# A change to a kernel

A Trainium2 kernel in raw Bass. Each change is traced through the code before it is run; then its result is given, and at the end why.

## The inputs

From the reference program:

~~~python
D_MODEL = 1024
BATCH = 1
SEQ = 512
DEPTH = 2
HEAD_DIM = 64
ATTN_W = D_MODEL // 2
N_Q_HEADS = ATTN_W // HEAD_DIM
N_KV_HEADS = N_Q_HEADS // 4
GQA_GROUP = N_Q_HEADS // N_KV_HEADS
KV_W = N_KV_HEADS * HEAD_DIM
CONV_W = D_MODEL // 4
CONV_HEADS = CONV_W // HEAD_DIM
CONV_K = 3
FFT_W = D_MODEL // 4
FFT_GROUP_DIM = 64
FFT_GROUPS = FFT_W // FFT_GROUP_DIM
MIX_W = ATTN_W + CONV_W + FFT_W
IN_SIZES = (ATTN_W, KV_W, KV_W, ATTN_W, CONV_W, CONV_W, CONV_W, CONV_W, FFT_W, FFT_W)
IN_W = sum(IN_SIZES)
GRID_W = 64
ROPE_THETA = 10000.0
ROPE_HALF = HEAD_DIM // 2
Q_BLOCK = 128
RMS_EPS = 1e-6
LN_EPS = 1e-5
DEEPNORM_ALPHA = (2 * DEPTH) ** 0.25
DEEPNORM_BETA = (8 * DEPTH) ** -0.25
ADA_SCALE = 0.1
N_EVEN = (DEPTH + 1) // 2
N_ODD = DEPTH // 2
D_FF = 2816
FFN_RES = 0.5
NORM_EPS = 1e-6
CHUNK = 64
CONV_W_2 = 4
GLA_HEADS = 4
GLA_DK = 64
GLA_DV = 128
GLA_LORA = 16
GLA_GATE_NORM = 16.0
GLA_QK = GLA_HEADS * GLA_DK
GLA_V = GLA_HEADS * GLA_DV
GDN_HEADS = 4
GDN_DK = 128
def setup_inputs(seed=0):
    out = dict(first_inputs(seed))
    for name, value in second_inputs(seed + 1).items():
        if name != "x":
            out[name + "_2"] = value
    return out
def setup_inputs(seed=0):
    import zlib
    import numpy as np
    out = dict(_drawn_inputs(seed))
    spreads = {}
    factors = {'b_ada': 4.133,
     'q_gain': 8.0,
     'k_gain': 8.0,
     'rwkv_a0_2': 3.509,
     'rwkv_k_k_2': 12.143,
     'rwkv_ln_w_2': 2.96,
     'rwkv_ln_b_2': 6.693,
     'lru_ba_2': 64.0,
     'lru_bx_2': 45.066,
     'lru_conv_b_2': 3.206}
    for name, (base, spread) in spreads.items():
        noise = np.random.default_rng([zlib.crc32(name.encode()), seed]).standard_normal(out[name].shape)
        drawn = base * np.exp(spread * noise) if base else spread * noise
        out[name] = __import__('jax').numpy.asarray(drawn.astype(out[name].dtype))
    for name, factor in factors.items():
        out[name] = (out[name] * factor).astype(out[name].dtype)
    return out
~~~

## The kernel

This version passes the check below. Parts that the changes do not touch are left out, as marked.

~~~python
from contextlib import ExitStack
import numpy as np
import concourse.bass as bass
from concourse import mybir
F32 = mybir.dt.float32
F32R = mybir.dt.float32r
ALU = mybir.AluOpType
ACT = mybir.ActivationFunctionType
AX_X = mybir.AxisListType.X
P = 128
D = 1024
T = 512
# ... lines 13 to 16 left out
CH = 64
# ... lines 18 to 26 left out
LEVELS = 6
# ... lines 28 to 77 left out
CSTS = [("ident", P), ("onesD", P), ("cos", T), ("sin", T), ("reset", T), ("incl", P), ("strict", P),
        *[(f"{m}c", CH) for m in ("ident", "incl", "strict", *[f"lev{b}" for b in range(LEVELS)])], ("hidec", CH), ("ones128", P), ("ones1", P),
# ... lines 80 to 93 left out
    def signal(step=None):
# ... lines 95 to 104 left out
def write_program(nc, known, x_in, w_k, w_d0, w_d1, w_shift, w_ada, c_in, vec_in, cst_in, small_in, dft_in, out):
    with ExitStack() as ctx:
# ... lines 107 to 122 left out
        GATE = sb("silu_gate", [P, 4, T])
# ... lines 124 to 128 left out
        STATE = sb("state", [P, 4 * P])
        NORM = sb("norm_columns", [P, 12])
        PS = [ctx.enter_context(nc.psum_tensor(f"bank{i}", [P, T], F32)) for i in range(8)]
# ... lines 132 to 148 left out
        pe_signal, pe_so_far, pe_done = step_counter("pe", sem("pe_steps"), known, seen)
        act_signal, act_so_far, act_done = step_counter("act", sem("act_steps"), known, seen)
        dve_signal, dve_so_far, dve_done = step_counter("dve", sem("dve_steps"), known, seen)
        def v(name, j=0):
            return VEC[:, VCOL[name] + j:VCOL[name] + j + 1]
        def cst(name, a=0, b=None):
            c, n = CCOL[name]
            return CST[:, c + a:c + (n if b is None else b)]
# ... lines 157 to 168 left out
        def col(tt, w=P):
# ... lines 170 to 205 left out
        for q, half in enumerate(HALVES):
            FFN_GROUPS += [("pair", q, p, w) for p in range(half) for w in range(2)]
# ... lines 208 to 231 left out
        LOWER, SCORE, STATE_KEPT = [tile(28), tile(29)], [tile(30), tile(31)], tile(27)
        DXS, DXT = [tile(25), tile(26)], [cst("cos"), cst("sin")]
        DNT, DNXS = [tile(9), tile(10)], [cst("sel"), STATE[:]]
# ... lines 235 to 247 left out
        KEYED = [tile(i) for i in (32, 33, 34, 35)]
        Z = [tile(40), tile(41), cst("sin"), cst("sel")]
        XS, XT = [tile(12), tile(22)], [tile(23), cst("cos")]
        NT, NXS = [GATE[:, 0, :], GATE[:, 1, :]], [GATE[:, 2, :], GATE[:, 3, :]]
# ... lines 252 to 254 left out
        def by_head(ap):
            return ap.rearrange("p (h c) -> p h c", c=CH)
        def mask_heads(name):
            return cst(name + "c").unsqueeze(1).broadcast_to([P, 8, CH])
# ... lines 259 to 330 left out
        def _(pe):
            def mm(o, lhsT, rhs, start=True, stop=True):
                return pe.matmul(o, lhsT, rhs, start=start, stop=stop, skip_group_check=True)
            def step(ins, *name):
                ins.then_inc(*pe_signal(name if len(name) > 1 else name[0]))
# ... lines 336 to 405 left out
            def spread(norm):
                pe.wait_ge(*dve_done("rstd", norm))
                for tt in range(TT):
                    ins = mm(PS[7][:, col(tt)], RSTD[:, 0, 4 + tt:5 + tt].broadcast_to([P, P]), cst("ident"))
# ... lines 410 to 415 left out
            def layer_norm(norm):
# ... lines 417 to 426 left out
                elif norm[0] == "ln":
# ... lines 428 to 439 left out
                    for tt in range(TT):
                        ins = mm(PS[6][:, col(tt)], NORM[:, 8 + tt:9 + tt].broadcast_to([P, P]), cst("ident"))
# ... lines 442 to 456 left out
            def token_major(name, t0, n, bank):
                for t in range(n):
                    pe.wait_ge(tile_copied, COPIED[name] + t0 + t + 1)
                    for tt in range(TT):
                        ins = pe.transpose(PS[bank + t][:, col(tt)], tile(t0 + t)[:, col(tt)], cst("ident"))
                    step(ins, "turn", name, t)
            def first_block(l):
# ... lines 464 to 503 left out
                def scores(p):
# ... lines 505 to 515 left out
                    step(ins, "score", l, p)
                def turn(p, s):
# ... lines 518 to 522 left out
                    for st in range(TT):
                        ins = pe.transpose(PS[4 + s][:, col(st)], probs(p, s)[:, col(st)], cst("ident"))
# ... lines 525 to 615 left out
            def ffn(f):
# ... lines 617 to 626 left out
                for q, half in enumerate(HALVES):
# ... lines 628 to 632 left out
                    for j in range(first, 2 * half):
# ... lines 634 to 640 left out
                    u0, n = UNIT0[f"down{f}{q}"], half // 2
                    for t in range(KT):
                        bank_free("down", q, t)
                        for part in range(2):
# ... lines 645 to 647 left out
                            for k in range(n):
# ... lines 649 to 651 left out
                                ins = product(o, wh[:, col(k)], wl[:, col(k)], HID[:, x, :], HID[:, 12 + x, :],
                                              x == 0, x == half - 1)
                            ins.then_inc(unit_used, 1)
                post_rms(f)
            def even_mixer():
# ... lines 657 to 675 left out
                def decay_inputs():
                    pe.wait_ge(*act_done("gate", 1))
                    pick = cst("ident", DA_ROW, DA_ROW + 64).rearrange("p (w x) -> p w x", w=2)[:, :, 0:4]
# ... lines 679 to 690 left out
                def turn_values(h):
# ... lines 692 to 694 left out
                    for tt in range(TT):
                        ins = pe.transpose(PS[5 + h % 2][:, col(tt)], tile(GV + h)[:, col(tt)], cst("ident"))
                    step(ins, "vtok", h)
                def turn_gla_keys():
                    for j in range(2):
                        pe.wait_ge(*dve_done("kdec", j))
                        for tt in range(TT):
                            ins = pe.transpose(PS[3 + j][:, col(tt)], tile(27 + j)[:, col(tt)], cst("ident"))
# ... lines 703 to 744 left out
                def turn_keys(h):
# ... lines 746 to 754 left out
                    for tt in range(TT):
                        ins = pe.transpose(bank[:, col(tt)], tile(DK + h)[:, col(tt)], cst("ident"))
# ... lines 757 to 765 left out
                def decay_rows(g):
# ... lines 767 to 769 left out
                    step(mm(PS[3 + g].rearrange("p (h c) -> p h c", c=CH), cst("ident"),
# ... lines 771 to 777 left out
                def spread_head(c, h):
                    for tt in range(TT):
                        ins = mm(PS[7][:, col(tt)], small(c)[:, 4 * tt + h:4 * tt + h + 1].broadcast_to([P, P]), cst("ident"))
# ... lines 781 to 801 left out
                                         tile(DK + h)[:, col(c, CH)], BIG[:, DK + h:DK + h + 5:4, col(c, CH)])
                        step(ins, "dkq", tt)
                def each_block():
                    for x in range(2):
# ... lines 806 to 830 stand in the diff
                        pe.wait_ge(*dve_done("dqk", h - 1))
                    else:
                        pe.wait_ge(*dve_done("glascaled", 2))
                    spread_head(C_EGC, h)
                def turn_delta_values(h):
                    pe.wait_ge(*(act_done("dvtok", h - 1) if h else dve_done("dqk", 3)))
                    pe.wait_ge(*act_done("dsilu", 8 + h))
                    for tt in range(TT):
                        ins = pe.transpose(PS[7][:, col(tt)], tile(DV + h)[:, col(tt)], cst("ident"))
# ... lines 840 to 849 left out
                        mm(PS[6][:, h * P + r:h * P + r + CH], STATE[:, col(h)], tile(DQ + h)[:, col(c, CH)],
                           start=(h == 0 and r == 0), stop=False)
                def solved(c):
                    tt, r = c // 2, slice(CH * (c % 2), CH * (c % 2) + CH)
# ... lines 854 to 861 stand in the diff
                    step(ins, "dx", c)
                def to_state(c):
                    tt, r = c // 2, slice(CH * (c % 2), CH * (c % 2) + CH)
                    pe.wait_ge(*act_done("dv", c))
# ... lines 866 to 873 left out
                def delta_squares(tt):
# ... lines 875 to 877 left out
                    for h in range(4):
                        at = 4 * tt + h
                        ins = mm(PS[3 if tt == 3 else 7][:, at:at + 1], DXS[tt % 2][:, col(h)], cst("ones128", 0, 1))
                    step(ins, "dms", tt)
                def delta_scale(tt):
# ... lines 883 to 885 left out
                    for h in range(4):
                        at = 4 * tt + h
                        ins = mm(ROW_BANK[tt][:, col(h)], small(C_RSTD)[:, at:at + 1].broadcast_to([P, P]), cst("ident"))
                    step(ins, "drows", tt)
                leading_units(u0, [dense_bank(name, j)[:] for j in range(LEAD)], name)
                for j in range(LEAD, U_SOLVE):
# ... lines 892 to 938 left out
                    elif j == 21:
                        gla_scale(2)
                    if j not in (15, 19):
                        part(j, 6 if j == 10 else 5 if j == 18 else 4, KT)
# ... lines 943 to 950 stand in the diff
                    nx(0, level)
                    nx(1, level)
                    if level % 2:
                        part(u, 4, 6)
# ... lines 955 to 1069 left out
            def rwkv():
# ... lines 1071 to 1082 left out
                def tokens(tt):
                    for q in TOKEN_ORDER[tt > 0]:
# ... lines 1085 to 1089 left out
                        for j in range(4):
                            ins = pe.transpose(PS[4 + q][:, col(j)], tile(base + j)[:, col(tt)], cst("ident"))
                        step(ins, "rtok", tt, q)
                def each_matrix():
                    for j in range(4):
                        for s in range(2):
                            for r in (0, CH):
                                yield j, s, r, hc(2 * j + s)
                def key_values(tt):
                    pe.wait_ge(*act_done("rtok", tt, 0))
                    pe.wait_ge(*dve_done("raak", tt))
# ... lines 1101 to 1132 stand in the diff
                    step(ins, "rw", tt)
                    if tt < 2:
                        pe.wait_ge(*act_done("rtok", 3, g))
                    else:
                        pe.wait_ge(*dve_done("ruc", 3))
                    for j, s, r, h in each_matrix():
                        ins = mm(PS[4 + g][r:r + CH, h], XT[g][r:r + CH, h], Z[tt][r:r + CH, h])
                    step(ins, "ru", tt)
# ... lines 1141 to 1146 left out
                    return ins
                def from_state(c):
                    if c == 0:
                        return
                    tt, r = c // 2, CH * (c % 2)
                    pe.wait_ge(*act_done("rw", tt))
                    pe.wait_ge(*dve_done("rstate", c - 1))
                    if c == 4:
                        pe.wait_ge(*act_done("ru", 3))
                    for j in range(4):
                        for s in range(2):
                            f = slice(CH * s, CH * s + CH)
                            ins = mm(PS[4 + s][r:r + CH, col(j, CH)], tile(24 + j)[f, col(c, CH)], STATE[f, col(j, CH)])
                    step(ins, "rws", c)
                    pe.wait_ge(*pe_done("ryc", c - 1))
# ... lines 1162 to 1168 left out
                def to_state(c):
                    tt, r = c // 2, CH * (c % 2)
                    pe.wait_ge(*(dve_done("ruc", c) if c else act_done("ru", 0)))
# ... lines 1172 to 1228 left out
                for tt in range(1, TT):
                    matrices(tt)
                    key_values(tt - 1)
                    tokens(tt)
# ... lines 1233 to 1240 stand in the diff
                        nx(a, level)
                        nx(b, level)
                        if together:
                            from_state(c)
# ... lines 1245 to 1302 left out
        def _(act):
            def a(o, i, func, *name, bias=0.0, scale=1.0, chain=True, accum=None):
                extra = {} if accum is None else {"accum_out": accum}
                ins = nc.scalar.activation(o, i, func, bias=bias, scale=scale, **extra)
                ins.then_inc(*act_signal((name if len(name) > 1 else name[0]) if name else None))
                if chain:
                    act.wait_ge(*act_so_far())
# ... lines 1310 to 1313 left out
            def kept_rstd(norm):
                act.wait_ge(*pe_done("spread", norm))
                a(RSTD[:, 1, :], PS[7][:], ACT.Copy, "rstd", norm, chain=False)
# ... lines 1317 to 1325 left out
            def shifted_squares(k, l):
                act.wait_ge(*dve_done("xs", ("pln", l), k))
# ... lines 1328 to 1337 left out
            def following_norm(l):
# ... lines 1339 to 1344 left out
                a(NORM[:, 8:12], PS[0][:, 0:T:P], ACT.Copy, "mean", norm, chain=False)
                a(NORM[:, 0:4], PS[0][:, 0:T:P], ACT.Square, "off", norm, chain=False)
                variance_root(norm)
            def high(u):
# ... lines 1349 to 1354 left out
                nc.scalar.activation(WH[:, u % SPLIT, 0:w], RING[:, u % SLOTS, 0:w], ACT.Copy).then_inc(unit_high, 1)
            def split_tiles(name, source, after=None):
                for k in range(KT):
                    act.wait_ge(*(after or dve_done("t", name, k)))
                    a(H[:, k, :], source(k), ACT.Copy, "t", name, k, chain=False)
            def project(name, dest=None, scale=None):
                u0, c0 = UNIT0[name], COPIED[name]
                for j in range(COUNT[name]):
                    if dest is not None:
# ... lines 1364 to 1368 left out
                        nc.scalar.activation(tile(dest + j), dense_bank(name, j)[:], ACT.Copy,
                                             scale=1.0 if scale is None else scale(j)).then_inc(tile_copied, 1)
                    high(u0 + j + SPLIT)
                    if name.startswith("firstout"):
                        l = int(name[8])
                        if j == 4:
                            act.wait_ge(*pe_done("mean4", ("pln", l)))
                            a(tile(18), PS[6][:], ACT.Copy, "mean4", ("pln", l), scale=2.0, chain=False)
# ... lines 1377 to 1393 left out
            def pre_norm(name, w, after):
                for k in range(KT):
                    act.wait_ge(*after(k))
                    a(H[:, k, :], X[:, k, :], ACT.Copy, "t", name, k, scale=v("nw", w * 8 + k), chain=False)
                    a(tile(k), X[:, k, :], ACT.Square, "sq", name, k, chain=False)
            def turned(name, t0, n, bank):
                for t in range(n):
                    act.wait_ge(*pe_done("turn", name, t))
                    a(tile(t0 + t), PS[bank + t][:], ACT.Copy, "turn", name, t, chain=False)
            def first_block(l):
# ... lines 1404 to 1413 left out
                for j in range(K0, FILLING):
                    evict(j, ACT.Copy)
# ... lines 1416 to 1421 left out
                def turned_probs(p, s):
# ... lines 1423 to 1425 left out
                    a(BIG[:, 24 + 4 * s:28 + 4 * s, col(p % 4)], by_tt(PS[4 + s][:]), ACT.Copy, "pT", l, p, s, chain=False)
                def ft(tt):
                    act.wait_ge(*pe_done("ft", l, tt))
                    a(tile(TURNED_BY_FT[tt]), PS[6 + tt][:], ACT.Copy, "ft", l, tt, chain=False)
                def high_of_output(k):
                    act.wait_ge(*(dve_done("yattn", l, k) if k < 4 else dve_done("conv", l, k - 4) if k < 6 else
                                  dve_done("four", l, k - 6)))
                    a(H[:, k, :], tile(Y_FIRST[k]), ACT.Copy, "t", f"firstout{l}", k, chain=False)
                for p in range(PAIRS + 1):
                    if p % 2 == 0 and 2 <= p <= 12:
                        if p == 2:
                            act.wait_ge(*dve_done("rope", l, 4))
                        evict(FILLING + p // 2 - 1, ACT.Copy)
                    if p == 12:
                        act.wait_ge(*dve_done("conv", l, 1))
                        act.wait_ge(*pe_done("fmix", l))
                        a(GATE[:, 2, :], PS[6][:], ACT.Copy, "fmix", l, chain=False)
# ... lines 1443 to 1462 left out
            def ffn(f):
                for q, half in enumerate(HALVES):
# ... lines 1465 to 1469 left out
                    for p in range(half):
# ... lines 1471 to 1478 left out
                        a(HID[:, p, :], GATE[:, 2 + p % 2, :], ACT.Copy, "hidden", f, q, p, chain=False)
                    if q == 1:
                        root_table()
                    for t in range(KT):
# ... lines 1483 to 1485 left out
                        if q == 0:
                            act.wait_ge(unit_used, down + 2 * t + 2)
                            a(tile(24 + t), ffn_bank("down", 0, t)[:], ACT.Copy, "downed", f, 0, t, chain=False)
# ... lines 1489 to 1493 left out
            def even_mixer():
# ... lines 1495 to 1522 left out
                def turned_values(h):
                    act.wait_ge(*pe_done("vtok", h))
                    a(tile(GV + h), PS[5 + h % 2][:], ACT.Copy, "vtok", h, chain=False)
                def turned_gla_keys():
                    for j in range(2):
                        act.wait_ge(*pe_done("kdT", j))
                        a(tile(25 + j), PS[3 + j][:], ACT.Copy, "kdT", j, chain=False)
                def first_tap(j):
# ... lines 1531 to 1534 left out
                    a(tile(y), tile(EVEN_TILE[j]), ACT.Copy, "tap", t, scale=v("gdnconv", 36 + t), chain=False)
# ... lines 1536 to 1541 left out
                def turned_keys(h):
# ... lines 1543 to 1546 left out
                    for tt in range(TT):
                        a(GATE[:, h, col(tt)], bank[:, col(tt)], ACT.Copy, *(("kdec", h) if tt == TT - 1 else ()),
                          scale=small(C_KDEC)[:, 4 * tt + h:4 * tt + h + 1], chain=False)
                def gla_output(h):
                    act.wait_ge(*pe_done("o", "gla", h))
# ... lines 1552 to 1559 stand in the diff
                        a(tile(DV + h)[:, col(tt)], PS[7][:, col(tt)], ACT.Copy, *(("dvtok", h) if tt == TT - 1 else ()),
                          scale=small(C_KLEN)[:, 4 * tt + h:4 * tt + h + 1], chain=False)
                def silu_of(j):
                    act.wait_ge(tile_copied, c0 + j + 1)
                    a(tile(EVEN_TILE[j]), tile(EVEN_TILE[j]), ACT.Silu, "silu", j, chain=False)
                def solved(c):
                    tt, r = c // 2, slice(CH * (c % 2), CH * (c % 2) + CH)
                    act.wait_ge(*pe_done("dx", c))
                    a(BIG[r, DV:DV + 4, col(tt)], by_tt(PS[4][r, :]), ACT.Copy, "dv", c, chain=False)
                def output(tt):
# ... lines 1570 to 1572 left out
                    a(DXS[tt % 2], PS[6][:], ACT.Square, chain=False)
                    a(BIG[:, DQ:DQ + 4, col(tt)], by_tt(PS[6][:]), ACT.Copy, "dsq", tt, chain=False)
# ... lines 1575 to 1612 left out
                    if j == 18:
                        for g in range(2):
                            act.wait_ge(*dve_done("fade0", g))
                            a(FADE[g], FADE[g], ACT.Exp, "fade", g, chain=False)
# ... lines 1617 to 1628 stand in the diff
                        high(u0 + j + SPLIT)
                        if level == 5:
                            turned_delta_values(3)
                        silu_of(j)
# ... lines 1633 to 1646 left out
                def split(k):
                    act.wait_ge(*(dve_done("y", k) if k < 4 else dve_done("dscaled", 3)))
                    a(H[:, k, :], tile(Y_MIX[0][k]), ACT.Copy, "t", "mixout0", k, chain=False)
# ... lines 1650 to 1660 left out
            def odd_projection():
# ... lines 1662 to 1688 left out
                for j in range(N_ODD):
# ... lines 1690 to 1704 left out
                    else:
# ... lines 1706 to 1709 left out
                        a(tile(SHIFTED[j]), raw(j), ACT.Copy, "kept", j, scale=KEPT[:, SHIFTED[j]:SHIFTED[j] + 1],
# ... lines 1711 to 1754 left out
            def rwkv():
                for tt in range(TT):
                    if tt:
# ... lines 1758 to 1760 left out
                        a(Z[tt - 1], PS[4][:], ACT.Copy, "rz", tt - 1, chain=False)
                    else:
                        act.wait_ge(*dve_done("bonus", 3))
                    for q in TOKEN_ORDER[tt > 0]:
                        base = TOKENS[q][1]
                        act.wait_ge(*pe_done("rtok", tt, q))
                        a(BIG[:, base:base + 4, col(tt)], by_tt(PS[4 + q][:]), ACT.Copy, "rtok", tt, q, chain=False)
# ... lines 1768 to 1770 left out
                act.wait_ge(*pe_done("rz", 3))
                a(Z[3], PS[4][:], ACT.Copy, "rz", 3, chain=False)
                def output(tt):
                    act.wait_ge(*pe_done("ryc", 2 * tt + 1))
                    a(BIG[:, 0:4, col(tt)], by_tt(PS[7][:]), ACT.Copy, "ry", tt, chain=False)
# ... lines 1776 to 1783 stand in the diff
                        act.wait_ge(*pe_done("rw", tt))
                        for odd in range(2):
                            a(BIG[:, 24:28, tt * P + CH * odd:tt * P + CH * odd + CH],
                              by_head(PS[2 * (tt % 2) + 1 - odd][:, 0:256]), ACT.Copy,
                              *(("rw", tt) if odd else ()), chain=False)
                        act.wait_ge(*pe_done("ru", tt))
                        a(Z[tt], PS[4 + tt % 2][:], ACT.Copy, "ru", tt, chain=False)
                def high_of_lru(k):
                    a(H[:, k, :], tile(Y_MIX[1][k]), ACT.Copy, "t", "mixout1", k, chain=False)
# ... lines 1793 to 1798 left out
                def high_of_output(tt):
                    act.wait_ge(*dve_done("rfinal", tt))
                    if tt < 3:
                        a(H[:, 4:8, col(tt)], BIG[:, 0:4, col(tt)], ACT.Copy, "ty", tt, chain=False)
                    else:
                        for j in range(4):
                            a(H[:, 4 + j, col(tt)], tile(j)[:, col(tt)], ACT.Copy, "t", "mixout1", 4 + j, chain=False)
# ... lines 1806 to 1826 left out
            for l in range(DEPTH):
                if l:
                    following_norm(l)
                else:
# ... lines 1831 to 1836 left out
                    for side in range(2):
                        act.wait_ge(*pe_done("modrow", side))
                        a(GATE[0:1, 2 + side, :], PS[side][0:1, :], ACT.Copy, "modrow", side, chain=False)
# ... lines 1840 to 1867 left out
        def _(dve):
            ve = nc.vector
            def d(ins, *name, chain=True, pair=False):
                ins.then_inc(*dve_signal((name if len(name) > 1 else name[0]) if name else None))
                steps, value = dve_so_far()
                if pair:
                    dve.wait_ge(steps, value - 1)
                elif chain:
                    dve.wait_ge(steps, value)
# ... lines 1877 to 1931 left out
            def residual_norm(l):
                norm = ("pln", l)
                d(ve.tensor_tensor(tile(15), X[:, 7, :], tile(18), ALU.subtract), "xs", norm, KT - 1)
# ... lines 1935 to 2048 left out
            def first_block(l):
# ... lines 2050 to 2108 left out
                for p in range(PAIRS + 1):
# ... lines 2110 to 2112 left out
                    if p < PAIRS:
                        dve.wait_ge(*pe_done("score", l, p))
# ... lines 2115 to 2146 left out
            def residual(l):
                norm = ("pln", l)
                def shifted(k):
                    d(ve.tensor_tensor(tile(8 + k), X[:, k, :], tile(18), ALU.subtract), "xs", norm, k, chain=False)
# ... lines 2151 to 2191 left out
            def ffn(f):
# ... lines 2193 to 2196 left out
                for q, half in enumerate(HALVES):
                    up, down = UNIT0[f"ffn{f}{q}"], UNIT0[f"down{f}{q}"]
                    for p in range(half):
# ... lines 2200 to 2226 left out
            def even_mixer():
# ... lines 2228 to 2262 left out
                def decay_rows():
                    for g in range(2):
                        d(ve.tensor_tensor(by_head(GC_ROWS[g]), two_tts(g, small(C_GC)), mask_heads("ident"), ALU.mult),
# ... lines 2266 to 2296 left out
                def fade_difference(g):
                    dve.wait_ge(*pe_done("gcrows", g))
                    d(ve.tensor_tensor(by_head(FADE[g]), by_head(PS[3 + g][:]), two_tts(g, small(C_GC)), ALU.subtract),
                      "fade0", g, chain=False)
                def fade_masked():
                    for g in range(2):
                        dve.wait_ge(*act_done("fade", g))
                        d(ve.tensor_tensor(by_head(FADE[g]), by_head(FADE[g]), two_tts(g, small(C_D)), ALU.mult), chain=(g == 1))
# ... lines 2305 to 2307 left out
                def key_products(tt):
                    dve.wait_ge(*pe_done("dkq", tt))
                    kq = PS[3 + tt].rearrange("p (h x c) -> p h x c", h=4, x=2)
                    at = slice(256 * (tt % 2), 256 * (tt % 2) + 256)
                    fade = by_head(FADE[tt // 2][:, at])
# ... lines 2313 to 2342 stand in the diff
                        d(ve.tensor_tensor(tile(x + h), tile(x + h), PS[7][:], ALU.mult), *(("dqk", h) if x == DQ else ()),
                          chain=False)
                def from_values(c):
                    tt, r = c // 2, slice(CH * (c % 2), CH * (c % 2) + CH)
# ... lines 2347 to 2382 left out
                for j in range(U_SOLVE):
# ... lines 2384 to 2417 left out
                        fade_masked()
                        query_lengths()
                        gla_scaled(0)
                    elif 20 <= j <= 21:
# ... lines 2422 to 2435 stand in the diff
                        scaled(U_SOLVE + level // 2)
                for c in range(NCH):
                    if c:
                        from_values(c)
# ... lines 2440 to 2613 left out
            def rwkv():
                dve.wait_ge(unit_used, UNIT0["mix1"] + N_ODD)
                for tt in range(TT):
# ... lines 2617 to 2629 left out
                    for s in range(2):
                        masked(by_head(GATE[:, tt, 256 * s:256 * s + 256]), 2 + s, 1, "strict", *(("raak", tt) if s else ()))
                    for s in range(2):
                        masked(by_head(KEYED[tt][:, 256 * s:256 * s + 256]), s, 1, "strict")
                    dve.wait_ge(*pe_done("rtok", tt, 2))
                    for s in range(2):
# ... lines 2636 to 2673 stand in the diff
                    tt, r = c // 2, slice(CH * (c % 2), CH * (c % 2) + CH)
                    dve.wait_ge(*act_done("ru", tt))
                    dve.wait_ge(*pe_done("rws", c))
                    for s in range(2):
                        z = Z[tt][r, 256 * s:256 * s + 256]
                        d(ve.tensor_tensor(z, z, PS[4 + s][r, 0:256], ALU.add), *(("ruc", c) if s else ()), chain=False)
                def new_state(c):
# ... lines 2681 to 2691 left out
                    if c < NCH - 2:
                        decay = STAT[:, 2, :].rearrange("p (j c) -> p j c", c=NCH)[:, :, c + 1:c + 2]
                        d(ve.tensor_tensor(by_head(STATE[:, 256:512]), by_head(STATE[:, 0:256]),
                                           decay.broadcast_to([P, 4, CH]), ALU.mult))
                low(UNIT0["mixout1"] + 3)
                for half in range(2):
# ... lines 2698 to 2716 stand in the diff
                      "h", "mixout1", k, chain=False)
                def group_norm(tt, stage):
                    y = BIG[:, 0:4, col(tt)]
                    if stage == 0:
# ... lines 2721 to 2803 left out
def _weights(a):
# ... lines 2805 to 2813 left out
    def ffn(i, j):
        at = 0
        for half, down in zip(HALVES, (down0, down1)):
            f = slice(at * P, (at + half) * P)
            g, u = _units(a["ffn_w_gate_2"][i, j][:, f]), _units(a["ffn_w_up_2"][i, j][:, f])
            k_units.append(np.stack([g, u], 1).reshape(2 * half, P, UNIT))
            w = a["ffn_w_down_2"][i, j][f].reshape(2, half // 2, P, KT, P)
            down.append(w.transpose(3, 0, 2, 1, 4).reshape(2 * KT, P, half // 2 * P))
            at += half
# ... lines 2823 to 2887 left out
def _constants():
# ... lines 2889 to 2893 left out
    half = 32
    inv_freq = (f32(1.0) / (f32(10000.0) ** (np.arange(0, half, 2, dtype=f32) / f32(half)))).astype(f32)
    row, column = np.arange(T) // 64, np.arange(T) % 64
    p = np.arange(P)
    position = np.where((p % 64 < half)[:, None], row, column).astype(f32)
# ... lines 2899 to 2909 left out
    put("ident", np.eye(P))
    put("incl", same & (query >= key))
    put("strict", same & (query > key))
    blocks = {name: out[0:CH, CCOL[name][0]:CCOL[name][0] + CH] for name in ("ident", "incl", "strict")}
# ... lines 2914 to 2920 stand in the diff
    put("onesD", 1.0 / D)
    put("ones128", 1.0 / P)
    put("ones1", 1.0)
    put("blk1", (key // 64 == query // 64))
# ... lines 2925 to 2973 left out
~~~

## The check

Each version is built for the chip and then run in the instruction-level simulator with its race detector on. The run must end, and the outputs must be finite and agree with the reference within bounds. A version can fail by a data race, a semaphore race, a deadlock, NaN or inf, wrong values, a read of memory that it has not written, or a refusal by the build. The simulator fills memory that was never written with NaN and refuses most reads of bytes that still belong to an earlier tile.

## Change 1, to the kernel above

~~~diff
--- before.py
+++ after.py
@@ -806,25 +806,23 @@
                         for h in range(4):
                             for r in (0, CH):
                                 yield r, dhead(x, h)
+                def to_sum(g):
+                    pe.wait_ge(*dve_done("dxt", g))
+                    pe.wait_ge(*dve_done("score", 3))
+                    for r in (0, CH):
+                        mm(PS[4 + 2 * g][r:r + CH, :], cst("identc")[r:r + CH, :], DXT[g][r:r + CH, :], stop=False)
                 def nx(g, b):
-                    if b:
-                        pe.wait_ge(*dve_done("dxs", g, b - 1))
-                    else:
-                        pe.wait_ge(*dve_done("dnT", g, 0))
-                        pe.wait_ge(*dve_done("score", 3))
+                    pe.wait_ge(*dve_done("dxs", g, b - 1))
                     for r, x in each_block():
-                        ins = mm(PS[3 + 2 * g][r:r + CH, x], DNT[g][r:r + CH, x],
-                                 DXS[g][r:r + CH, x] if b else cst("identc")[r:r + CH, :])
+                        ins = mm(PS[3 + 2 * g][r:r + CH, x], LOWER[g][r:r + CH, x], DXS[g][r:r + CH, x])
                     step(ins, "dnx", g, b)
                 def xnx(g, b):
-                    pe.wait_ge(*act_done("dnx", g, b))
-                    pe.wait_ge(*dve_done("dxt", g, b - 1))
-                    if b < LEVELS - 1:
-                        for r, x in each_block():
-                            ins = mm(PS[3 + 2 * g][r:r + CH, x], DXT[g][r:r + CH, x], DNXS[g][r:r + CH, x])
-                        step(ins, "dxs", g, b)
+                    pe.wait_ge(*dve_done("dnx", g, b))
+                    if b > 1:
+                        pe.wait_ge(*act_done("dxt", g, b - 1))
                     for r, x in each_block():
-                        ins = mm(PS[4 + 2 * g][r:r + CH, x], DNXS[g][r:r + CH, x], DXT[g][r:r + CH, x])
+                        ins = mm(PS[4 + 2 * g][r:r + CH, x], DNXS[g][r:r + CH, x], DXT[g][r:r + CH, x],
+                                 start=False, stop=(b == LEVELS - 1))
                     step(ins, "dxt", g, b)
                 def decay_query_key(h):
                     if h:
@@ -854,8 +852,8 @@
                     if c:
                         pe.wait_ge(*dve_done("dvv", c))
                     else:
-                        pe.wait_ge(*dve_done("dxt", 0, LEVELS - 1))
-                        pe.wait_ge(*dve_done("dxt", 1, LEVELS - 1))
+                        pe.wait_ge(*act_done("dxt", 0, LEVELS - 1))
+                        pe.wait_ge(*act_done("dxt", 1, LEVELS - 1))
                         pe.wait_ge(*act_done("dvtok", 3))
                     for h in range(4):
                         ins = mm(PS[4][r, col(h)], DXT[tt // 2][r, dhead(tt, h)], tile(DV + h)[r, col(tt)])
@@ -943,8 +941,8 @@
                     if j == LEAD:
                         rms_of(("pre", name), (tile(0), dve_done("sum", name)))
                 u = U_SOLVE
-                nx(0, 0)
-                nx(1, 0)
+                to_sum(0)
+                to_sum(1)
                 decay_query_key(0)
                 part(u, 0, 4)
                 for level in range(1, LEVELS):
@@ -1101,32 +1099,31 @@
                     for j, s, r, h in each_matrix():
                         ins = mm(PS[4][r:r + CH, h], GATE[r:r + CH, tt, h], token_head(8, tt, r, j, s))
                     step(ins, "rz", tt)
+                def to_sum(tt):
+                    g = tt % 2
+                    pe.wait_ge(*dve_done("xt", tt))
+                    if tt >= 2:
+                        pe.wait_ge(*act_done("rw", tt - 2))
+                    for r in (0, CH):
+                        mm(PS[2 * g + 1][r:r + CH, :], cst("identc")[r:r + CH, :], XT[g][r:r + CH, :], stop=False)
                 def nx(tt, b):
                     g = tt % 2
-                    if b:
-                        pe.wait_ge(*dve_done("xs", tt, b - 1))
-                    else:
-                        pe.wait_ge(*dve_done("nT", tt, 0))
-                        if tt >= 2:
-                            pe.wait_ge(*act_done("rw", tt - 2))
+                    pe.wait_ge(*dve_done("xs", tt, b - 1))
                     for j, s, r, h in each_matrix():
-                        ins = mm(PS[2 * g][r:r + CH, h], NT[g][r:r + CH, h],
-                                 XS[g][r:r + CH, h] if b else cst("identc")[r:r + CH, :])
+                        ins = mm(PS[2 * g][r:r + CH, h], KEYED[tt][r:r + CH, h], XS[g][r:r + CH, h])
                     step(ins, "nx", tt, b)
                 def xnx(tt, b):
                     g = tt % 2
-                    pe.wait_ge(*act_done("nx", tt, b))
-                    pe.wait_ge(*dve_done("xt", tt, b - 1))
-                    if b < LEVELS - 1:
-                        for j, s, r, h in each_matrix():
-                            ins = mm(PS[2 * g][r:r + CH, h], XT[g][r:r + CH, h], NXS[g][r:r + CH, h])
-                        step(ins, "xs", tt, b)
+                    pe.wait_ge(*dve_done("nx", tt, b))
+                    if b > 1:
+                        pe.wait_ge(*act_done("xt", tt, b - 1))
                     for j, s, r, h in each_matrix():
-                        ins = mm(PS[2 * g + 1][r:r + CH, h], NXS[g][r:r + CH, h], XT[g][r:r + CH, h])
+                        ins = mm(PS[2 * g + 1][r:r + CH, h], NXS[g][r:r + CH, h], XT[g][r:r + CH, h],
+                                 start=False, stop=(b == LEVELS - 1))
                     step(ins, "xt", tt, b)
                 def solve(tt):
                     g = tt % 2
-                    pe.wait_ge(*dve_done("xt", tt, LEVELS - 1))
+                    pe.wait_ge(*act_done("xt", tt, LEVELS - 1))
                     for j, s, r, h in each_matrix():
                         ins = mm(PS[2 * g + (r == 0)][CH * s:CH * s + CH, col(j, CH)], token_head(24, tt, r, j, s),
                                  XT[g][r:r + CH, h])
@@ -1233,8 +1230,8 @@
                 key_values(TT - 1)
                 for half in range(2):
                     a, b = 2 * half, 2 * half + 1
-                    nx(a, 0)
-                    nx(b, 0)
+                    to_sum(a)
+                    to_sum(b)
                     for level in range(1, LEVELS):
                         c = level - 1
                         together = half == 1 and c < 4
@@ -1552,8 +1549,8 @@
                     a(tile(GV + h), PS[3 + h][:], ACT.Copy, chain=False)
                     a(GSQ[h], PS[3 + h][:], ACT.Square, "glasq", h, chain=False)
                 def inverse_copy(g, level):
-                    act.wait_ge(*pe_done("dnx", g, level))
-                    a(DNXS[g], PS[3 + 2 * g][:], ACT.Copy, "dnx", g, level, chain=False)
+                    act.wait_ge(*(dve_done("dxs", g, level) if level < LEVELS - 1 else pe_done("dxt", g, level)))
+                    a(DXT[g], PS[4 + 2 * g][:], ACT.Copy, "dxt", g, level, chain=False)
                 def turned_delta_values(h):
                     act.wait_ge(*pe_done("dvtok", h))
                     for tt in range(TT):
@@ -1617,12 +1614,13 @@
                 silu_of(U_DZ)
                 silu_squares(U_DV + 3)
                 for level in range(1, LEVELS):
+                    if level == 5:
+                        turned_delta_values(1)
                     inverse_copy(0, level)
                     inverse_copy(1, level)
                     if level == 4:
                         turned_delta_values(0)
                     elif level == 5:
-                        turned_delta_values(1)
                         turned_delta_values(2)
                     if level % 2:
                         j = U_SOLVE + level // 2
@@ -1776,8 +1774,8 @@
                 for half in range(2):
                     for level in range(1, LEVELS):
                         for tt in (2 * half, 2 * half + 1):
-                            act.wait_ge(*pe_done("nx", tt, level))
-                            a(NXS[tt % 2], PS[2 * (tt % 2)][:], ACT.Copy, "nx", tt, level, chain=False)
+                            act.wait_ge(*(dve_done("xs", tt, level) if level < LEVELS - 1 else pe_done("xt", tt, level)))
+                            a(XT[tt % 2], PS[2 * (tt % 2) + 1][:], ACT.Copy, "xt", tt, level, chain=False)
                         if half == 1 and level in (3, 5):
                             output(level // 2 - 1)
                     for tt in (2 * half, 2 * half + 1):
@@ -2313,30 +2311,18 @@
                     d(stt(by_head(LOWER[tt // 2][:, at]), kq[:, :, 0, :], -1.0, fade, ALU.mult, ALU.mult), chain=False)
                     d(ve.tensor_tensor(by_head(SCORE[tt // 2][:, at]), kq[:, :, 1, :], fade, ALU.mult), "score", tt,
                       chain=(tt == 3))
-                def level_mask(g, b):
-                    d(ve.tensor_tensor(by_head(DNT[g]), by_head(LOWER[g]), mask_heads(f"lev{b}"), ALU.mult), "dnT", g, b,
-                      chain=(b == 0))
                 def start_inverse(g):
-                    level_mask(g, 0)
-                    d(ve.tensor_tensor(by_head(DXT[g]), by_head(DNT[g]), mask_heads("ident"), ALU.add), "dxt", g, 0, chain=False)
-                def first_level(g):
-                    dve.wait_ge(*pe_done("dnx", g, 0))
-                    dve.wait_ge(*dve_done("dxt", g, 0))
-                    level_mask(g, 1)
-                    d(ve.tensor_tensor(by_head(DXS[g]), by_head(PS[3 + 2 * g][:]), mask_heads("ident"), ALU.add), "dxs", g, 0,
-                      chain=False)
-                def next_mask(g, b):
+                    d(ve.tensor_tensor(by_head(DNT[g]), by_head(LOWER[g]), mask_heads("lev0"), ALU.mult))
+                    d(ve.tensor_tensor(by_head(DXT[g]), by_head(DNT[g]), mask_heads("ident"), ALU.add), "dxt", g)
+                    d(ve.transpose(DXS[g], DXT[g]), "dxs", g, 0, chain=False)
+                def masked_product(g, b):
+                    dve.wait_ge(*pe_done("dnx", g, b))
+                    d(ve.tensor_tensor(by_head(DNXS[g]), by_head(PS[3 + 2 * g][:]), mask_heads(f"lev{b}"), ALU.mult),
+                      "dnx", g, b, chain=False)
+                def turned_sum(g, b):
                     if b < LEVELS - 1:
-                        dve.wait_ge(*pe_done("dnx", g, b))
-                        level_mask(g, b + 1)
-                def update(g, b):
-                    if b < LEVELS - 1:
-                        dve.wait_ge(*pe_done("dxs", g, b))
-                        dve.wait_ge(*dve_done("dxs", g, b - 1))
-                        d(ve.tensor_tensor(DXS[g], DXS[g], PS[3 + 2 * g][:], ALU.add), "dxs", g, b, chain=False)
-                    dve.wait_ge(*pe_done("dxt", g, b))
-                    dve.wait_ge(*dve_done("dxt", g, b - 1))
-                    d(ve.tensor_tensor(DXT[g], DXT[g], PS[4 + 2 * g][:], ALU.add), "dxt", g, b, chain=False)
+                        dve.wait_ge(*pe_done("dxt", g, b))
+                        d(ve.transpose(DXS[g], PS[4 + 2 * g][:]), "dxs", g, b, chain=False)
                 def decayed(h):
                     dve.wait_ge(*pe_done("rows", C_EGC, h))
                     for x in (DK, DQ):
@@ -2422,14 +2408,12 @@
                         gla_scaled(j - 19)
                     if j - 1 in EVEN_CONV:
                         taps(j - 1)
-                first_level(0)
-                first_level(1)
                 decayed(0)
                 for level in range(1, LEVELS):
-                    next_mask(0, level)
-                    next_mask(1, level)
-                    update(0, level)
-                    update(1, level)
+                    masked_product(0, level)
+                    masked_product(1, level)
+                    turned_sum(0, level)
+                    turned_sum(1, level)
                     if level <= 3:
                         decayed(level)
                     if level % 2:
@@ -2636,38 +2620,24 @@
                         at = slice(tt * P + CH * s, tt * P + CH * s + CH)
                         masked(BIG[:, 28:32, at], s, 0, "incl")
                         masked(BIG[:, 4:8, at], 2 + s, 0, "incl", *(("rmasked", tt) if s else ()))
-                def level_mask(tt, b):
-                    g = tt % 2
-                    d(ve.tensor_tensor(by_head(NT[g]), by_head(KEYED[tt]), mask_heads(f"lev{b}"), ALU.mult), "nT", tt, b,
-                      chain=(b == 0))
                 def start_inverse(tt):
                     g = tt % 2
                     dve.wait_ge(*(pe_done("ru", tt - 2) if tt >= 2 else pe_done("rz", 3)))
                     if tt < 2:
                         dve.wait_ge(*dve_done("rmasked", 3))
-                    level_mask(tt, 0)
-                    d(ve.tensor_tensor(by_head(XT[g]), by_head(NT[g]), mask_heads("ident"), ALU.add), "xt", tt, 0,
-                      chain=False)
-                def first_level(tt):
+                    d(ve.tensor_tensor(by_head(NT[g]), by_head(KEYED[tt]), mask_heads("lev0"), ALU.mult))
+                    d(ve.tensor_tensor(by_head(XT[g]), by_head(NT[g]), mask_heads("ident"), ALU.add), "xt", tt)
+                    d(ve.transpose(XS[g], XT[g]), "xs", tt, 0, chain=False)
+                def masked_product(tt, b):
                     g = tt % 2
-                    dve.wait_ge(*pe_done("nx", tt, 0))
-                    dve.wait_ge(*dve_done("xt", tt, 0))
-                    level_mask(tt, 1)
-                    d(ve.tensor_tensor(by_head(XS[g]), by_head(PS[2 * g][:]), mask_heads("ident"), ALU.add), "xs", tt, 0,
-                      chain=False)
-                def next_mask(tt, b):
-                    if b < LEVELS - 1:
-                        dve.wait_ge(*pe_done("nx", tt, b))
-                        level_mask(tt, b + 1)
-                def update(tt, b):
+                    dve.wait_ge(*pe_done("nx", tt, b))
+                    d(ve.tensor_tensor(by_head(NXS[g]), by_head(PS[2 * g][:]), mask_heads(f"lev{b}"), ALU.mult),
+                      "nx", tt, b, chain=False)
+                def turned_sum(tt, b):
                     g = tt % 2
                     if b < LEVELS - 1:
-                        dve.wait_ge(*pe_done("xs", tt, b))
-                        dve.wait_ge(*dve_done("xs", tt, b - 1))
-                        d(ve.tensor_tensor(XS[g], XS[g], PS[2 * g][:], ALU.add), "xs", tt, b, chain=False)
-                    dve.wait_ge(*pe_done("xt", tt, b))
-                    dve.wait_ge(*dve_done("xt", tt, b - 1))
-                    d(ve.tensor_tensor(XT[g], XT[g], PS[2 * g + 1][:], ALU.add), "xt", tt, b, chain=False)
+                        dve.wait_ge(*pe_done("xt", tt, b))
+                        d(ve.transpose(XS[g], PS[2 * g + 1][:]), "xs", tt, b, chain=False)
                 def add_state(c):
                     if c == 0:
                         return
@@ -2698,19 +2668,17 @@
                     a, b = 2 * half, 2 * half + 1
                     start_inverse(a)
                     start_inverse(b)
-                    first_level(a)
-                    first_level(b)
                     for level in range(1, LEVELS):
                         c = level - 1
                         together = half == 1 and c < 4
-                        next_mask(a, level)
-                        next_mask(b, level)
+                        masked_product(a, level)
+                        masked_product(b, level)
                         if together:
                             add_state(c)
-                        update(a, level)
+                        turned_sum(a, level)
                         if together:
                             new_state(c)
-                        update(b, level)
+                        turned_sum(b, level)
                 def low_of_lru(k):
                     dve.wait_ge(*act_done("t", "mixout1", k))
                     d(ve.tensor_tensor(H[:, KT + k, :], tile(Y_MIX[1][k]), H[:, k, :].bitcast(F32), ALU.subtract),
@@ -2914,7 +2882,7 @@
     for b in range(LEVELS):
         w = 1 << b
         level = (key // (2 * w) == query // (2 * w)) & (key // w % 2 == 0) & (query // w % 2 == 1)
-        blocks[f"lev{b}"] = level[0:CH, 0:CH]
+        blocks[f"lev{b}"] = level[0:CH, 0:CH] if b == 0 else level[0:CH, 0:CH].T
     for name, block in blocks.items():
         put(name + "c", np.concatenate([block, block], 0))
     put("hidec", np.where(p[:, None] % CH > np.arange(CH)[None, :], -1e30, 0.0))
~~~

### Trace

1. The diff, in order.
 - PE, even mixer: `to_sum(g)` seeds PS[4]/PS[6] from DXT. `nx` multiplies by LOWER into PS[3]/PS[5]. `xnx` accumulates in PS[4]/PS[6] with `start=False`.
 - `solved(0)` waits for ACT's `dxt` at level 5. The calls `nx(g,0)` become `to_sum(g)`.
 - PE, rwkv: the same with KEYED, XS, XT and NXS, products in PS[0]/PS[2] and sums in PS[1]/PS[3]. `solve` waits for ACT.
 - ACT: `inverse_copy` moves the sum bank to DXT. `turned_delta_values(1)` moves ahead of the level 5 copies. The rwkv copy moves PS[1]/PS[3] to XT.
 - DVE: `start_inverse` also transposes. `masked_product` writes DNXS/NXS, and `turned_sum` transposes the bank into DXS/XS. `first_level`, `next_mask` and `update` go.
 - Constants: `lev1` to `lev5` are transposed, `lev0` is kept.

2. Algebra. LOWER holds N transposed, [key, query], and DXT holds X transposed. `nx` gives `LOWER.T @ DXS` = N X with the query on the partition, so the mask must be [query, key], which is what `.T` supplies. Before level b, X is block diagonal with blocks of 2^b, so masking N X equals multiplying the masked N by X. `lev0` multiplies LOWER itself and rightly stays as it was. `xnx` adds (N_b X)^T X^T = (X N_b X)^T. The formula holds.

3. Does a DVE transpose suffice for 64x64 matrices? The Trainium skill's VectorE page says it transposes independent 32x32 blocks and moves none of them. `turned_sum` runs only for b = 1 to 4. After level 4 the nonzero blocks are exactly 32 wide and aligned at 0 or 32, so off-diagonal 32x32 blocks are zero. Level 5 needs no turned result. The first transpose has blocks of 2. Values are right. An fp32 PSUM source with an SBUF destination is within VectorE's access rules.

4. Accumulation bits. `to_sum` runs r = 0 and r = 64, each with start, over 64 partitions and 512 columns. The PSUM page scopes a start to the bank and the quadrants written, so the second leaves the first half's bits alone. `xnx` at b = 1..5 has `start=False` and adds everywhere. ACT and DVE only read between levels, which changes no bit.

5. Even mixer ordering, g = 0.
 - Level 1: `nx` waits for `dxs 0 0`. DVE masks PS[3] and signals `dnx`. `xnx` waits for that and adds to PS[4]. DVE waits for PE's `dxt 0 1` and transposes PS[4]. ACT waits for `dxs 0 1`, so the two reads of bank 4 are not simultaneous.
 - Level 3: `nx` waits for `dxs 0 2`, and `xnx` additionally for ACT's `dxt 0 2`, so both readers are done before the next accumulation and the new DXT is in place.
 - Level 5: ACT waits for PE's `dxt 0 5`, and `solved(0)` waits for both ACT copies before using PS[4] and DXT. No race in these lines.

6. Is DXS (tiles 25, 26) written too early? It held `kdT`. The call site of the even `start_inverse` and the GSQ tiles are in left-out lines, so this stays undecided. In rwkv, XS (tiles 12, 22) is written after `pe_done("rz", 3)`, which follows `tokens(3)` and `matrices(3)` on PE; for tt >= 2 it is after `ru` of tt-2, which follows the last `nx` there. That part closes.

7. Even mixer for a cycle. At level 5 ACT does `turned_delta_values(1)` first, then copies that now need `xnx(g,5)`. Previously the copies needed only `nx(g,5)`. This matters because anything ACT issues after a copy now comes later than that level's `xnx`. The PE places of `turn_delta_values` are left out, so the even half is not decided. The same question must be put to rwkv.

8. Rwkv, ACT stream, half 1. Per level: copy for tt = 2, copy for tt = 3, then `if half == 1 and level in (3, 5): output(level // 2 - 1)`. So `output(0)`, which reads all of PS[7] and signals `ry 0`, comes after both level 3 copies. Those copies now wait for `dve_done("xs", 2, 3)` and `dve_done("xs", 3, 3)`; before, they waited for `pe_done("nx", tt, 3)`.

9. DVE stream at level 3, c = 2: `masked_product(2)`, `masked_product(3)`, `add_state(2)`, `turned_sum(2)`, `new_state(2)`, `turned_sum(3)`. `turned_sum(2)` waits for PE's `xt 2 3`, hence for `xnx(2,3)`.

10. PE stream at level 3: `nx(2,3)`, `nx(3,3)`, then `if together: from_state(c)` with c = 2, and the `xnx` calls follow. `from_state(2)` issues `rws 2`, then waits for `ryc 1`, and goes on through left-out lines. The wait on the previous chunk's y completion just before them indicates that chunk 2's y work in PS[7] begins there.

11. Must chunk 2 wait for `ry 0`? `output(tt)` always reads the same `PS[7][:]` as four tiles by 128 tokens. Token tile 0 is chunks 0 and 1, and chunk 2 opens token tile 1 in the same bank. Writing it before ACT has evacuated tile 0 would lose tile 0, so the passing code has to hold PE for `act_done("ry", 0)` before chunk 2's first PS[7] write. ACT's placing of `output(0)` at level 3, the level of c = 2, fits this. The wait line itself is left out; the need for it follows from the printed bank use.

12. Closing the chain. In `from_state(2)` PE holds for `ry 0`. ACT reaches `output(0)` only after its copy of XT for tt = 2, level 3. That needs `xs 2 3` from DVE, which needs `xt 2 3` from PE, and `xnx(2,3)` is queued behind `from_state(2)`. PE, ACT and DVE then wait in a ring. In the old version the copy needed only `nx(2,3)`, already issued, and so `output(0)` ran.

13. Does another position for the y work escape? Were the write in `to_state(2)` ahead of its state product, DVE's `new_state(2)` would wait on it before `turned_sum(3)`, and ACT's copy for tt = 3 would still stand before `output(0)`: again a ring. Only y work issued after both `xnx` calls and after the state product would avoid it, and the `ryc` wait inside `from_state` speaks against that.

14. Weighing. Algebra, block transposes, PSUM bits and bank hand-offs close. The even tile reuse is open but unsupported. The rwkv ring at half 1, level 3 would occur on every schedule, since each engine's order is fixed; it rests on one unprinted wait that PS[7]'s reuse requires. The forecast is a hang.

Verdict before the run: it deadlocks (chance of passing: 17 in 100).

### Result

The version failed with a data race.

~~~text
PsumBankConflict: PSUM bank conflict (core 0): PE WRITE(bank5) and the earlier Activation READ(bank5) both use PSUM bank 5, partitions 64-95, and nothing orders them: the earlier instruction is Activation instruction #1213 and engine PE is only synchronized with Activation instructions through #1212.
Prior Instruction I-17823 : ACT Activation wait:S[pe_steps]>=344 out=[dt.float32@work_set+20992:[[24576, 128], [1, 512]]] in=[dt.float32@bank5_set:[[512, 128], [1, 512]], 0, 1, 0] func=ActivationFunctionType.Copy  update:S[act_steps]++1
Current Instruction I-12276 :  PE Matmult out=[dt.float32@bank5_set+32768:[[512, 64], [1, 64]]] in=[dt.float32@state_set+32768:[[512, 64], [1, 64]], dt.float32@work_set+1585216:[[24576, 64], [1, 64]]] start_tensor_calc=True stop_tensor_calc=True tile_size=(64, 64) tile_position=(64, 64) 
~~~

## Trying a fix

The message's PE write takes STATE and tile 24 (64*24576 + 24*512 + 64) from partition 64: `from_state(1)`, s = 1, into PS[5]. ACT #1213 copies PS[5] to work offset 20992 = 41*512, `Z[1]`: `ru 1`. PE knows ACT only through #1212, `rw 1`, from `to_sum(3)`. Formerly `xnx(2, 1)` awaited ACT's `nx 2 1`, queued behind `ru 1`. The changed wait in `xnx` names DVE; the first ACT wait, `xt 2 1`, follows `from_state(1)`. PE needs `ru 1` before that overwrite; c = 1 beside the c = 4 wait is narrowest. The same delayed copies make step 12's ring likely: `output(0)` stands behind level 3 copies needing `xnx` after `from_state(2)`. Only `ryc 1`, already awaited there, feeds it, so it moves ahead.

~~~diff
--- before.py
+++ after.py
@@ -1149,6 +1149,6 @@
                     pe.wait_ge(*act_done("rw", tt))
                     pe.wait_ge(*dve_done("rstate", c - 1))
-                    if c == 4:
-                        pe.wait_ge(*act_done("ru", 3))
+                    if c in (1, 4):
+                        pe.wait_ge(*act_done("ru", 1 if c == 1 else 3))
                     for j in range(4):
                         for s in range(2):
@@ -1774,9 +1774,11 @@
                 for half in range(2):
                     for level in range(1, LEVELS):
+                        if half == 1 and level == 3:
+                            output(0)
                         for tt in (2 * half, 2 * half + 1):
                             act.wait_ge(*(dve_done("xs", tt, level) if level < LEVELS - 1 else pe_done("xt", tt, level)))
                             a(XT[tt % 2], PS[2 * (tt % 2) + 1][:], ACT.Copy, "xt", tt, level, chain=False)
-                        if half == 1 and level in (3, 5):
-                            output(level // 2 - 1)
+                        if half == 1 and level == 5:
+                            output(1)
                     for tt in (2 * half, 2 * half + 1):
                         act.wait_ge(*pe_done("rw", tt))
~~~

The `ru 1` wait orders the read of PS[5] before `from_state(1)`; ACT's copy needs only `ru 1` from PE, issued earlier, so no ring arises. Moving `output(0)` removes the likely level 3 ring, since `ryc 1` precedes the rest of `from_state(2)`. `output(1)` keeps its place. The remaining risk is another ordering that the old ACT waits supplied to left-out lines, or wrong values not yet reached; a pass is more likely than not. Chance of passing: 77 in 100.

The patched version passed the check.

The run confirms that the `ru 1` wait orders the read and write in question, and that the whole program ends with values in bounds; the patched version was not run on a chip. It is a cure. The wait is not quite the narrowest, as the try has it: it also holds the one product into PS[4] that `from_state(1)` issues before its first product into PS[5]. Moving `output(0)` rests on left-out lines and puts the level 3 XT copies behind `ry 0`; no run tested that hunk alone.

## Why change 1 failed

The PSUM page of the Trainium skill gives the rule: two engines that use one bank and quadrant need an order between them. Before the change that order came indirectly, from ACT's program order and a PE wait meant for another bank. On a chip an overlap would raise `PSUM_COLLISION`, and an early write would destroy sums not yet copied to `Z[1]`. Whether the timing meets there is not run.

The trace in hindsight. No step visited `from_state(1)` at level 2. Step 10 began at level 3, c = 2, and step 14 declared "bank hand-offs close" although step 5 had traced only the even mixer. No step asked which banks other than the inverse banks the removed ACT waits had guarded. Listing PE's ACT waits from the one in `to_sum(3)` on shows `rw` 1 as the newest that counts when `from_state(1)` starts writing banks 4 and 5. The printed `if c == 4:` wait on `ru` 3 marks the same hand-off.

The ring of steps 8 to 13 was not reached, since the race comes at level 2. The need for PE to hold for `ry` 0 was inferred from the reuse of PS[7], so the ring is likely but not run. Step 13 rests on left-out lines as well: neither the position of the y work nor the wait in `new_state` is printed. In the patched version `output(0)` stands before the level 3 copies, so that ring is absent there; `output(1)` still follows the level 5 copies, and the run ended.

To carry over. When a change removes a cross-engine wait or points it at another engine, find every later access on the waiting engine that relied on it, for an unrelated buffer or PSUM bank too, and see that another wait still orders it. Here that access is PE's write to bank 5, which had to follow the `ru` copy that preceded the removed `nx` copy on ACT.
